# A change to a kernel

A Trainium2 kernel in raw Bass. Each change is traced through the code before it is run; then its result is given, and at the end why.

## The inputs

From the reference program:

~~~python
D_MODEL = 1024
BATCH = 1
SEQ = 256
DEPTH = 1
M_HEADS = 4
M_HEAD_DIM = 128
M_WIDTH = M_HEADS * M_HEAD_DIM
M_CONV = 4
M_CHUNK = 64
A_HEADS = 8
A_HEAD_DIM = 64
A_WIDTH = A_HEADS * A_HEAD_DIM
MOBA_BLOCK = 256
MOBA_TOPK = 3
Q_BLOCK = 64
ROPE_THETA = 10000.0
D_FF = ((8 * D_MODEL + 3 * 256 - 1) // (3 * 256)) * 256
N_MOD = 6
IN_SPLITS = (M_WIDTH, M_WIDTH, M_WIDTH, M_WIDTH, M_HEADS, M_HEADS, A_WIDTH, A_WIDTH, A_WIDTH, D_MODEL, D_MODEL)
D_IN = 4 * M_WIDTH + 2 * M_HEADS + 3 * A_WIDTH + 2 * D_MODEL
F_GATE_OFFSET = 4 * M_WIDTH + M_HEADS
RMS_EPS = 1e-6
DEPTH_2 = 2
N_MEM = 256
EPS = 1e-6
A_WIDTH_2 = 512
CONV_WIDTH = 3
POOL_WINDOWS = (2, 4, 8, 16)
POOL_GROUP = 128
B_WIDTH = 512
C_HEADS = 8
C_LATENT = 128
C_HEAD_DIM = 64
IDX_HEADS = 8
IDX_DIM = 64
DSA_TOPK_MAX = 256
Q_BLOCK_2 = 128
REL_BUCKETS = 32
REL_MAX_DIST = 128
D_HEADS = 4
D_KEY = 128
D_VAL = 128
CHUNK = 64
X_HEADS = 4
X_HEAD_DIM = 256
N_KEYS = 128
N_EXPERTS = 16384
PEER_HEADS = 8
PEER_TOPK = 16
def setup_inputs(seed=0):
    out = dict(first_inputs(seed))
    for name, value in second_inputs(seed + 1).items():
        if name != "x":
            out[name + "_2"] = value
    return out
def setup_inputs(seed=0):
    import zlib
    import numpy as np
    out = dict(_drawn_inputs(seed))
    spreads = {}
    factors = {'norm1_g': 7.333,
     'norm2_g': 4.44,
     'conv_b': 8.0,
     'm_norm_g': 7.896,
     'even_pool_scale_2': 3.864,
     'odd_kv_norm_2': 8.0,
     'odd_hg_norm_2': 8.0,
     'mem_norm_2': 8.0,
     'xattn_norm_2': 8.0,
     'peer_norm_2': 5.382,
     'final_norm_2': 2.826}
    for name, (base, spread) in spreads.items():
        noise = np.random.default_rng([zlib.crc32(name.encode()), seed]).standard_normal(out[name].shape)
        drawn = base * np.exp(spread * noise) if base else spread * noise
        out[name] = jnp.asarray(drawn.astype(out[name].dtype))
    for name, factor in factors.items():
        out[name] = (out[name] * factor).astype(out[name].dtype)
    return out
~~~

## The kernel

This version passes the check below. Parts that the changes do not touch are left out, as marked.

~~~python
from contextlib import ExitStack
import numpy as np
import concourse.bass as bass
from concourse import mybir
ALU = mybir.AluOpType
ACT = mybir.ActivationFunctionType
AXX = mybir.AxisListType.X
F32 = mybir.dt.float32
U32 = mybir.dt.uint32
I32 = mybir.dt.int32
F32R = mybir.dt.float32r
P = 128
S = 256
NT = S // P
D = 1024
KD = D // P
BLK = 512
# ... lines 18 to 20 left out
MH, MDH, MW = 4, 128, 512
AH, ADH, AW = 8, 64, 512
DFF = 2816
NF = DFF // P
# ... lines 25 to 29 left out
XH, XDH = 4, 256
# ... lines 31 to 33 left out
PARTS = 4
# ... lines 35 to 50 left out
CONST = {}
# ... lines 52 to 63 left out
class Plan:
    def __init__(self):
        self.first, self.fills, self.banks, self.former = {}, [], [], []
        self.marks, self.taken = 0, {"vector": 0, "scalar": 0}
        self.at, self.held, self.filled_last = 0, set(), {}
    def add(self, stage, n=1, taker="vector", marks=None, hold=False):
        self.first[stage] = len(self.fills), self.marks
        for i in range(n):
            while self.at in self.held or hold and i == 0 and (self.at == 7 or self.at + 1 in self.held):
                self.at = (self.at + 1) % 8
            if not hold:
                self.taken[taker] += 1
            self.banks.append(self.at)
            self.former.append(self.filled_last.get(self.at))
            self.filled_last[self.at] = len(self.fills)
            if hold:
                self.held.add(self.at)
            self.at = (self.at + 1) % 8
            self.fills.append((self.marks + (i + 1 if marks is None else marks), taker, self.taken[taker]))
        self.marks += n if marks is None else marks
    def release(self, stage):
        first = self.first[stage][0]
# ... lines 86 to 89 left out
    def mark(self, stage, i=0):
        return self.fills[self.first[stage][0] + i][0]
    def bank(self, stage, i=0):
        return self.banks[self.first[stage][0] + i]
    def before(self, stage, i=0):
        n = self.former[self.first[stage][0] + i]
        return None if n is None else self.fills[n][1:]
    def took(self, stage, i=0):
        return self.fills[self.first[stage][0] + i][1:]
# ... lines 99 to 103 left out
def units_of(plan, name, n, between={}):
    plan.add(f"{name}_s0")
    plan.add(f"{name}_s1")
    for u in range(n):
# ... lines 108 to 117 stand in the diff
        p.add(f"{name}.{c}", taker="scalar")
    p.add(f"o_cT.{c}", taker="scalar")
# ... lines 120 to 173 left out
def make_plan():
# ... lines 175 to 179 left out
    p.add("ada", taker="scalar")
    p.add("z_qk", 4)
    p.add("z_gate")
    p.add("z_n", 10)
    p.add("a_T", 4)
# ... lines 185 to 204 stand in the diff
    p.add("T4", 4)
    p.add("e_pv", 2)
# ... lines 207 to 211 left out
    p.add("e_out", 4)
# ... lines 213 to 217 left out
    p.release("p_v3")
    return p
# ... lines 220 to 229 stand in the diff
    t += [("x_k1", 1), ("x_k1", 3), ("x_v1", 1), ("x_v1", 3)]
    for c in (2, 3):
        t += [(f"o_{name}.{c}", 0) for name in ("ik", "hf", "hi", "hg", "hq", "iq")]
        t += [(f"{name}.{c}", i) for name in ("o_ql", "o_out") for i in range(2)]
        t += [(f"{name}.{c}", i) for name in ("x_q", "x_o") for i in range(2)]
        t += [(f"p_q{n}.{c}", 0) for n in range(PH // 2)]
    return t
def weights_in_order(tiles):
    order, seen = [], {}
    for stage, i in tiles:
        name = stage.split(".")[0]
# ... lines 241 to 248 stand in the diff
    weight_no = weights_in_order(tiles)
    tile_no = {}
    for n, (stage, _) in enumerate(tiles):
        tile_no.setdefault(stage, n)
    with ExitStack() as ctx:
# ... lines 254 to 257 left out
        X = sb("X", [P, NT, D])
        H = sb("H", [P, NT, D])
        ht_at = nc.sbuf_base
        HT_hi = sb("HT_hi", [P, KD, S], F32R)
        HT_lo = sb("HT_lo", [P, KD, S], F32R)
# ... lines 263 to 268 stand in the diff
        const = sb("const", [P, NCONST])
        small = sb("small", [P, NSMALL])
# ... lines 271 to 276 left out
        def area(at, *shape):
            n = int(np.prod(shape))
            v = arena[:, at:at + n]
            if len(shape) == 1:
                return v
            names = "abc"[:len(shape)]
            return v.rearrange(f"p ({' '.join(names)}) -> p {' '.join(names)}", **dict(zip(names[1:], shape[1:])))
        def stat(at, *shape):
            n = int(np.prod(shape))
            v = st[:, at:at + n]
            if len(shape) == 1:
                return v
            names = "abc"[:len(shape)]
            return v.rearrange(f"p ({' '.join(names)}) -> p {' '.join(names)}", **dict(zip(names[1:], shape[1:])))
# ... lines 291 to 293 left out
        ident, flip, ones = (named_cols(const, CONST, n) for n in ("ident", "flip", "ones"))
        tri = named_cols(const, CONST, "tri")
        causal = named_cols(const, CONST, "causal").rearrange("p (t s) -> p t s", t=NT)
        freq, iota = named_cols(const, CONST, "freq"), named_cols(const, CONST, "iota")
        mod = area(0, 6, D)
        b_rows = area(6144, 8 + 5 * BLK)
        Z = area(8712, NT, 5 * BLK)
        ada_sum = area(8712, 4, 512)
        MV, MO, AQ, AV = 0, 512, 1024, 2048
        qk_raw = area(13832, 8, S + 3)
# ... lines 304 to 316 stand in the diff
        e_pvn = area(2048, NT, 512)
        e_u = area(3072, 4, S)
# ... lines 319 to 323 left out
        HT = area(2048, KD, P)
        p_g = area(3072, NT, SEL)
        p_half, p_tanh, p_w = (area(3328 + SEL * i, SEL) for i in range(3))
        rows_a = area(17024, 3, 2 * D)
        rows_b = nc.alloc_sbuf_tensor_at("rows_b", [P, 3, 2 * D], F32, offset=wl_at)
# ... lines 329 to 379 left out
        o_scr = area(13328, 2, 512)
        o_probs = [area(14352, 512), area(16400, 512)]
# ... lines 382 to 389 stand in the diff
        took = {"vector": sem("vector_took"), "scalar": sem("scalar_took")}
        part_landed = [sem(f"part_landed{i}") for i in range(RAW_RING)]
# ... lines 392 to 394 left out
        def S_(name):
            if name not in named:
                named[name] = sem(name)
            return named[name]
        class Steps:
            def __init__(self, eng, own, name):
                self.eng, self.own, self.name, self.count = eng, S_(own), name, {}
            def __call__(self, ins, signal=None):
# ... lines 403 to 405 left out
                self.eng.wait_ge(s, self.count[id(s)])
# ... lines 407 to 411 left out
            def all(self):
                self.eng.wait_ge(self.own, self.count[id(self.own)])
            def free(self, ins, stage, i=0, wait=True):
                who, n = plan.took(stage, i)
                assert who == self.name
                ins.then_inc(took[who], 1)
                if wait:
                    self.eng.wait_ge(took[who], n)
        def filled(eng, stage, i=0):
            eng.wait_ge(pe_filled, plan.mark(stage, i))
            return banks[:, plan.bank(stage, i), :]
        def after(eng, stage, i=0):
            who, n = plan.took(stage, i)
# ... lines 425 to 435 stand in the diff
            used.append([("part_used", n_signals + part + 1) if part < with_signal else (None, last) for part in range(PARTS)])
            n_signals += with_signal
        split = [n for n, (stage, i) in enumerate(tiles) if is_split(stage, i)]
        def wait_used(eng, n, part):
            name, count = used[n][part]
            eng.wait_ge(S_(name) if name else pe_filled, count)
        def wait_landed(eng, n, part):
            slot, turn = (PARTS * n + part) % RAW_RING, (PARTS * n + part) // RAW_RING
            eng.wait_ge(part_landed[slot], 16 * (turn + 1))
            return W[:, slot, :]
# ... lines 446 to 464 left out
        def _(sp):
# ... lines 466 to 469 left out
            def next_gain(m, read):
                sp.wait_ge(S_("h_ready"), read)
                n, slot = gain_loads[m]
                row(gain[:, slot, :], "norm", n * D, D).then_inc(S_(f"late_gain_in{slot}"), 16)
            def load_keys(l):
                sp.dma_start(p_keys[l].rearrange("p a b -> p (a b)"), io["keys"][l]).then_inc(S_("keys_in"), 16)
            def load_masks(c):
                sp.wait_ge(pe_filled, plan.mark(f"p_s3.{c - 1}"))
                sp.wait_ge(S_("lists_ready"), PH)
                sp.dma_start(h_mask.rearrange("p a b -> p (a b)"), io["masks"]).then_inc(S_("masks_in"), 16)
            def tables(stage, i):
                if (stage, i) == ("x_o", 1):
                    sp.wait_ge(pe_filled, plan.mark("e_out", 3))
# ... lines 483 to 503 left out
                elif i == 0 and stage in ("x_o.2", "x_o.3"):
                    c = int(stage[-1])
                    sp.wait_ge(pe_filled, plan.mark(f"o{c}_s3"))
# ... lines 507 to 533 left out
        def _(po):
# ... lines 535 to 538 left out
            po.dma_start(rel_sb[:], io["rel_bias"]).then_inc(S_("rel_in"), 16)
            po.dma_start(onehot, io["onehot"]).then_inc(S_("onehot_in"), 16)
            po.dma_start(pos_i[:], io["pos"]).then_inc(S_("pos_in"), 16)
            po.wait_ge(S_("h0T_split"), 2)
            po.dma_start(small[:], io["small"]).then_inc(S_("small_in"), 16)
            row(b_rows, "gate_b", 0, 8 + 5 * BLK).then_inc(S_("b_rows_in"), 16)
            after(po, "bias_rows")
            po.dma_start(bias_scratch, rb_sb).then_inc(S_("scratch_written"), 16)
            row(mod[:, 2:, :].rearrange("p a b -> p (a b)"), "ada_b", 2 * D, 4 * D).then_inc(S_("ada_b_rest_in"), 16)
            row(gain[:, 1, :], "norm", D, D).then_inc(S_("gain_in1"), 16)
            row(area(0, 2 * D), "b_g").then_inc(S_("b_g_in"), 16)
            lows = [SPLIT_RING]
            po.wait_ge(S_("lo_made"), SPLIT_RING)
            def low(stage, i=None):
                first = tile_no[stage]
                count = sum(st == stage for st, _ in tiles) if i is None else 1
                for n in range(first + (i or 0), first + (i or 0) + count):
                    skipped = SPLIT_RING if n == tile_no["z_qk"] else 0
                    assert parts_before(n) + skipped == lows[0]
                    for part in range(skipped, PARTS):
                        slot = lows[0] % SPLIT_RING
                        lows[0] += 1
                        po.wait_ge(S_("hi_made"), lows[0])
                        po.tensor_tensor(W_lo[:, slot, :], W[:, (PARTS * n + part) % RAW_RING, :],
                                         W_hi[:, slot, :].bitcast(F32), ALU.subtract).then_inc(S_("lo_made"), 1)
            low("z_qk")
            low("z_n")
            po.wait_ge(S_("m_row_free"), 1)
            row(m_row, "m_norm").then_inc(S_("m_row_in"), 16)
# ... lines 568 to 579 stand in the diff
            low("ff_u0")
            load_gain(3)
            for i in range(1, NF // 2):
                low(f"ff_u{i}")
                if i == 5:
                    load_gain(4)
            low("down")
            po.wait_ge(pe_filled, plan.mark("down", 3))
            po.dma_start(e_mat.rearrange("p a b -> p (a b)"), io["pool_mat"]).then_inc(S_("mat_in"), 16)
            low("x_k0")
            low("x_v0")
# ... lines 591 to 597 left out
            for c, (l, t) in enumerate(CHAINS):
                for j in range(SEL):
                    n, slot, turn = row_of(c, j)
                    if j % (2 * PK) == 0:
                        po.wait_ge(S_("eid_ready"), c * (PH // 2) + j // (2 * PK) + 1)
                    if n >= RING and on_vector(n - RING):
                        po.wait_ge(S_("row_added"), added(n - RING + 1))
                    elif n >= RING:
                        po.wait_ge(rows_done, n - RING + 1 - added(n - RING + 1))
# ... lines 607 to 610 left out
        def _(pe):
            def claim(stage, i=0):
                b = plan.before(stage, i)
                if b:
                    pe.wait_ge(took[b[0]], b[1])
                return banks[:, plan.bank(stage, i), :]
            def busy(stage, n):
                bank = claim(stage)
                at, width = CONST["causal"]
                for _ in range(n):
                    pe.matmul(bank, ident, const[:, at:at + width], start=True, stop=True)
            def raw(n, part):
                return wait_landed(pe, n, part).rearrange("p (k n) -> p k n", k=2)
            def product(n, fills, act, one=None, ready=None):
# ... lines 625 to 628 left out
                for part in range(PARTS) if one is None else [one]:
# ... lines 630 to 650 left out
                    if part < PARTS - 1:
                        mm.then_inc(S_("part_used"), 1)
# ... lines 653 to 672 left out
            def natural(stage, n_tiles, act=None, first=None, at=0):
                first = tile_no[stage] if first is None else first
                for n in range(n_tiles):
                    product(first + n, [(stage, at + 2 * n + t, [(slice(0, BLK), slice(0, BLK), cols_at(t * P, P), False)])
                                        for t in range(NT)], act)
            def attend(name, units, scores, n_keys, base, between={}):
                def score(u):
                    mm = scores(u, claim(f"{name}_s{u}"))
                    mm.then_inc(pe_filled, 1)
                score(0)
                score(1)
                for u, (p, t) in enumerate(units):
# ... lines 685 to 692 stand in the diff
                        after(pe, f"{name}_s{u}")
                    else:
                        pe.wait_ge(S_("probs_ready"), base + u + 1)
                    bank = claim(f"{name}_t{u}")
                    kt = n_keys(t)
                    for h in range(2):
                        for s in range(kt):
                            mm = pe.transpose(bank[:, (h * NT + s) * P:(h * NT + s + 1) * P],
                                              probs[:, u % 2, h * S + s * P:h * S + (s + 1) * P], ident)
                    mm.then_inc(pe_filled, 1)
# ... lines 703 to 740 left out
            def dense(stage, i, blocks, hooks=(1, 3)):
                n = tile_no[stage] + i
                bank = claim(stage, i)
                for part in range(PARTS):
# ... lines 745 to 751 left out
                    mm.then_inc(pe_filled if part == PARTS - 1 else S_("part_used"), 1)
# ... lines 753 to 762 left out
            def turn_norm(c, n, t):
# ... lines 764 to 766 left out
                turn(stage, [H[:, t, b * P:(b + 1) * P] for b in range(KD)])
                feed()
# ... lines 769 to 775 stand in the diff
                    for j in range(2):
                        k = 2 * part + j
                        mm = pe.matmul(bank, c_rep[:, k, :], w[:, j, :], start=(k == 0), stop=(k == KD - 1))
                    mm.then_inc(pe_filled if part == PARTS - 1 else S_("part_used"), 1)
            pe.wait_ge(S_("const_in"), 16)
            busy("ada_r0", 3)
            def ada_row(i):
                bank = claim(f"ada_r{i}")
                for part in range(PARTS):
                    w = raw(tile_no[f"ada_r{i}"], part)
# ... lines 786 to 788 left out
                    mm.then_inc(pe_filled if part == PARTS - 1 else S_("part_used"), 1)
# ... lines 790 to 803 left out
            for i in range(4):
                if i % 2 == 0:
                    after(pe, f"ada_r{i}")
                else:
                    pe.wait_ge(S_("ada_summed"), PARTS * (i // 2 + 1))
# ... lines 809 to 835 left out
            pe.matmul(bank[:, 4:8], ones, lf[:, 0, :], start=False, stop=True).then_inc(pe_filled, 1)
            pe.wait_ge(S_("g_ready"), 1)
            for p in range(2):
                bank = claim(f"m_g{p}")
                for h in range(2):
                    for t in range(NT):
                        g = gcol[:, t, 2 * p + h:2 * p + h + 1]
                        mm = pe.transpose(bank[:, h * S + t * P:h * S + (t + 1) * P], g.to_broadcast([P, P]), ident)
                mm.then_inc(pe_filled, 1)
            pe.wait_ge(S_("qk_ready"), 1)
            m_units = [(p, t) for p in range(2) for t in range(NT)]
            def m_scores(u, bank):
                p, t = m_units[u]
                for h in range(2):
# ... lines 850 to 856 stand in the diff
            after(pe, "a_T", 3)
            a_units = [(p, t) for p in range(4) for t in range(NT)]
            def a_scores(u, bank):
                p, t = a_units[u]
                for h in range(2):
                    b, q = place_of(2 * p + h, ADH)
# ... lines 863 to 892 stand in the diff
            for i in range(NF // 2):
# ... lines 894 to 902 stand in the diff
                for part in range(n_parts):
                    q = parts_before(tile_no["down"] + i) + part
                    pe.wait_ge(S_("lo_made"), q + 1)
                    hi, lo = W_hi[:, q % SPLIT_RING, :], W_lo[:, q % SPLIT_RING, :]
                    k = PARTS * (i % 2) + part
                    for t in range(NT):
                        for c in range(2):
                            for m, (x, w) in enumerate(((HT_hi, hi), (HT_lo, hi), (HT_hi, lo))):
                                mm = pe.matmul(banks[:, plan.bank("down", 2 * c + t), :], x[:, k, t * P:(t + 1) * P],
                                               w[:, c * BLK:(c + 1) * BLK], start=(i + part + m == 0),
                                               stop=(PARTS * i + part == NF - 1 and m == 2))
                    mm.then_inc(pe_filled if part == n_parts - 1 else S_("part_used"), 1)
# ... lines 915 to 950 left out
                    product(tile_no["e_out"] + n, fills, e_yT, part)
# ... lines 952 to 1112 left out
            def one_tile(n, stage, i, blocks, last):
                bank = claim(stage, i)
                for part in range(PARTS):
# ... lines 1116 to 1124 left out
                    elif last:
                        mm.then_inc(S_("part_used"), 1)
# ... lines 1127 to 1169 left out
                        one_tile(tile_no["x_o"] + n, "x_o", 2 * n + t,
                                 [(slice(0, BLK), slice(0, BLK), cols_at(t * P, P), False)], t == 1)
# ... lines 1172 to 1213 left out
                        product(tile_no["x_k1"] + n, fills, memT, part)
# ... lines 1215 to 1220 left out
                        product(tile_no["x_v1"] + n, fills, memT, part)
# ... lines 1222 to 1233 left out
        def _(act):
            step = Steps(act, "scalar_step", "scalar")
            highs = [0]
            def high(stage, first=0, end=PARTS, i=0):
                n = tile_no[stage] + i
                for part in range(first, end):
                    q = highs[0]
                    assert q == parts_before(n) + part, (stage, i, part)
                    highs[0] += 1
                    if q >= SPLIT_RING:
                        former = split[(q - SPLIT_RING) // PARTS]
                        wait_used(act, former, (q - SPLIT_RING) % PARTS)
                        if tiles[former] == ("down", 5):
                            act.wait_ge(S_("lo_made"), q - SPLIT_RING + 1)
                    act.activation(W_hi[:, q % SPLIT_RING, :], wait_landed(act, n, part), ACT.Copy).then_inc(S_("hi_made"), 1)
# ... lines 1249 to 1260 left out
            def attend(name, units, scale, PT, n_keys, base, sums):
                def probabilities(u):
                    p, t = units[u]
                    act.wait_ge(S_("smax_ready"), base + u + 1)
                    for h in range(2):
                        hd = 2 * p + h
                        step(act.activation(probs[:, u % 2, h * S:(h + 1) * S], scrA[:, u % 2, h * S:(h + 1) * S], ACT.Exp,
                                            bias=stat(612 + 2 * (u % 2) + h, 1), scale=scale,
                                            accum_out=sums[:, t, hd:hd + 1]), "probs_ready" if h else None)
                probabilities(0)
                for u, (p, t) in enumerate(units):
                    if u + 1 < len(units):
                        probabilities(u + 1)
                    leave(name, u, p, t, PT, n_keys)
# ... lines 1275 to 1336 left out
            for i in range(4):
# ... lines 1338 to 1340 left out
                act.activation(HT_hi[p], h0T[p], ACT.Copy).then_inc(S_("hT_hi"), 1)
# ... lines 1342 to 1359 left out
            m_units = [(p, t) for p in range(2) for t in range(NT)]
            for u, (p, t) in enumerate(m_units):
# ... lines 1362 to 1365 left out
                if u:
                    leave("m", u - 1, *m_units[u - 1], PT1, lambda t: t + 1)
            leave("m", 3, *m_units[3], PT1, lambda t: t + 1)
            act.wait_ge(S_("m_stab_ready"), 1)
# ... lines 1370 to 1383 stand in the diff
            high("w_out", i=1)
            high("ff_u0", 0, 2)
            norm(1, X, lambda t: after(act, "w_out", 2 + t))
            high("ff_u0", 2, 3)
            high_T("T1")
            high("ff_u0", 3)
            for i in range(NF // 2):
                if i + 1 < NF // 2:
                    high(f"ff_u{i + 1}", 0, 3)
# ... lines 1393 to 1402 left out
            for i in range(6):
                act.wait_ge(pe_filled, plan.mark(f"ff_u{NF // 2 - 1}") if i < 2 else plan.first["down"][1] + i - 1)
# ... lines 1405 to 1412 left out
            for b in range(2):
                act.wait_ge(pe_filled, plan.first["down"][1] + 5 + b)
# ... lines 1415 to 1437 left out
            def odd(c, t):
# ... lines 1439 to 1466 left out
                def decay(n):
                    bank = filled(act, f"h_d{n}.{c}")
                    if n >= 3:
                        act.wait_ge(pe_filled, plan.mark(f"h_s{n - 3}.{c}" if n > 3 or t else f"h_s1.{c}"))
# ... lines 1471 to 1538 left out
            def cross_probs(c, p, out, bias, sums):
                act.wait_ge(S_("x_max_ready"), 2 * c + p + 1)
                bank = filled(act, f"x_s.{c}", p)
                for h in range(2):
                    w = slice(h * S, (h + 1) * S)
                    ins = act.activation(out[:, p, w], bank[:, w], ACT.Exp, bias=stat(bias + 2 * p + h, 1),
                                         scale=XDH ** -0.5, accum_out=stat(sums + 2 * p + h, 1))
# ... lines 1546 to 1553 left out
            def joint():
# ... lines 1555 to 1594 left out
                act.wait_ge(pe_filled, plan.mark("x_v1", 3))
# ... lines 1596 to 1633 left out
        def _(v):
            step = Steps(v, "vector_step", "vector")
            def tt(out, a, b, op, signal=None):
                step(v.tensor_tensor(out, a, b, op), signal)
            def ts(out, a, s1, op0, s2=None, op1=None, signal=None):
                step(v.tensor_scalar(out, a, s1, s2, op0, op1) if op1 else v.tensor_scalar(out, a, s1, None, op0), signal)
            def stt(out, a, s, b, op0, op1, signal=None, accum=None):
                step(v.scalar_tensor_tensor(out=out, in0=a, scalar=s, in1=b, op0=op0, op1=op1, accum_out=accum), signal)
# ... lines 1642 to 1659 left out
            def gain_of(n):
                v.wait_ge(S_(f"gain_in{n % 2}"), 16 * ((n + 1) // 2))
                return gain[:, n % 2, :]
# ... lines 1663 to 1685 left out
            def take_blocks(stage, n, dst, scale=None, first=0):
                for i in range(first, first + n):
                    bank = filled(v, stage, i).rearrange("p (b t) -> p b t", b=2)
# ... lines 1689 to 1695 stand in the diff
                    if u >= 2:
                        v.wait_ge(S_("probs_ready"), self_base[0] + u - 1)
                    if mask is None:
                        ins = v.tensor_copy(out, bank)
                    else:
                        ins = v.tensor_tensor(out, bank, mask(t).unsqueeze(1).to_broadcast([P, 2, S]), ALU.add)
                    step.free(ins, f"{name}_s{u}")
# ... lines 1703 to 1712 stand in the diff
                n = out.shape[-1] // width
                bank = filled(v, stage, i)
# ... lines 1715 to 1718 left out
                step.free(v.tensor_tensor(out.rearrange("p (h d) -> p h d", h=n), bank.rearrange("p (h d) -> p h d", h=n),
                                          stat(640 - 8, n).unsqueeze(2).to_broadcast([P, n, width]), ALU.mult), stage, i)
            def head_norm(x, heads, squares, tmp, t):
                tt(tmp, x, x, ALU.mult)
# ... lines 1723 to 1734 left out
            def sum_ada(i):
                acc = ada_sum[:, 2 * i + 1, :]
# ... lines 1737 to 1752 left out
            shift, scale = stat(448, KD), stat(456, KD)
# ... lines 1754 to 1773 left out
            def first_low(part):
                v.wait_ge(S_("hi_made"), part + 1)
                step(v.tensor_tensor(W_lo[:, part, :], W[:, (PARTS * tile_no["z_qk"] + part) % RAW_RING, :],
# ... lines 1777 to 1783 left out
            modulated(2)
            modulated(3)
# ... lines 1786 to 1797 stand in the diff
                bank = filled(v, "z_qk", i)
                step(v.tensor_scalar(qk_raw[:, 2 * i, 3:], bank[:, 0:S], bq[:, 2 * i:2 * i + 1], None, ALU.add))
# ... lines 1800 to 1804 left out
            step.free(v.tensor_tensor(gates, bank[:, 0:16].rearrange("p (t g) -> p t g", t=NT),
                                      b_rows[:, 0:8].unsqueeze(1).to_broadcast([P, NT, 8]), ALU.add), "z_gate")
            absf = stat(32, NT, 4)
            stt(absf, gates[:, :, 4:8], -1.0, gates[:, :, 4:8], ALU.mult, ALU.max, "absf_ready")
# ... lines 1809 to 1861 left out
            m_units = [(p, t) for p in range(2) for t in range(NT)]
# ... lines 1863 to 1876 left out
            for u, (p, t) in enumerate(m_units):
# ... lines 1878 to 1881 left out
                if u >= 2:
                    v.wait_ge(pe_filled, plan.mark(f"m_t{u - 2}"))
                for h in range(2):
# ... lines 1885 to 1888 left out
                    if h:
                        step.free(ins, f"m_s{u}")
# ... lines 1891 to 1902 stand in the diff
            stt(den, den, -1.0, den, ALU.mult, ALU.max)
            v.wait_ge(S_("m_floor_ready"), 1)
            tt(den, den, floor, ALU.max)
# ... lines 1906 to 1908 left out
            for t in range(NT):
                bank = filled(v, "m_pv", t)
                step.free(v.tensor_tensor(hm[:, t, :].rearrange("p (h d) -> p h d", h=MH),
                                          bank.rearrange("p (h d) -> p h d", h=MH),
                                          den[:, t, :].unsqueeze(2).to_broadcast([P, MH, MDH]), ALU.mult), "m_pv", t)
# ... lines 1914 to 1917 left out
            for t in range(NT):
                x = hm[:, t, :]
                tt(x.rearrange("p (h d) -> p h d", h=MH), x.rearrange("p (h d) -> p h d", h=MH),
# ... lines 1921 to 1952 stand in the diff
                bank = filled(v, f"ff_u{i}")
                f = fT[:, 2 * i:2 * i + 2, :].rearrange("p a b -> p (a b)")
                step.free(v.tensor_tensor(f, bank, silu_g[:, i % 2, :], ALU.mult), f"ff_u{i}")
                if i == 3:
                    norm(2, mem_in, gain_of(2))
                if i == 7:
                    take_T("T2", memT)
            for i in range(6):
# ... lines 1961 to 1966 stand in the diff
            def take_mem_keys(l):
                take_blocks(f"x_k{l}", 4, x_kT)
# ... lines 1969 to 2050 left out
            def norm1(c, n, t, signal="h_ready"):
                if n < 7:
                    g = gain_of(n)
                else:
                    slot, count = gain_turn[norm_gain[c, n] if n < 10 else 6]
                    v.wait_ge(S_(f"late_gain_in{slot}"), count)
# ... lines 2057 to 2063 left out
            def odd(c, t):
# ... lines 2065 to 2120 left out
                score, work, mask = o_score[:, 0:n_keys], o_work[:, 0:n_keys], o_mask[:, 0:n_keys]
# ... lines 2122 to 2194 left out
                def add(i):
                    xs = X[:, i % 2, i // 2 * BLK:(i // 2 + 1) * BLK]
                    step.free(v.tensor_tensor(xs, filled(v, "x_o", i), xs, ALU.add), "x_o", i)
# ... lines 2198 to 2226 left out
            def top_heads(c, n, work):
# ... lines 2228 to 2232 left out
                cut = [slice(h * S, (h + 1) * S) for h in range(2)]
# ... lines 2234 to 2292 left out
def constants():
# ... lines 2294 to 2296 left out
        at, n = CONST[name]
# ... lines 2298 to 2322 left out
    for h in LEVELS[1:]:
# ... lines 2324 to 2326 left out
        masks.append(np.where(second[None], (a >= m) & (a <= x), (a > x) & (a < m)))
        masks.append((r[:, None] // (2 * h) == r[None] // (2 * h)) & ~second[:, None] & second[None])
    masks = np.concatenate([m.astype(f) for m in masks], 1)
    return {"const": const, "onehot": onehot, "pool_mat": pool_mat, "masks": masks}
def lay_out(a):
    def std(w):
        k = w.shape[0] // P
        return w.reshape(k, P, w.shape[1]).transpose(1, 0, 2).reshape(P, -1)
    def cut(w):
        return [std(w[:, c:c + BLK]) for c in range(0, w.shape[1], BLK)]
    w_in = a["w_in"][0]
# ... lines 2338 to 2354 stand in the diff
    t += kv[0] + [e[3], e[0], e[1], e[2]] + cut(np.roll(a["even_w_out_2"][0], -512, 0))
    wi = a["odd_w_in_2"][0]
    for l in range(2):
        if l:
# ... lines 2359 to 2361 left out
            t.append(std(np.concatenate([wi[:, c0:c0 + CR], wi[:, iw0:iw0 + 8], ik, ik,
                                         np.zeros((D, BLK - 264), np.float32)], 1)))
            hq, hf, hi, hg = cut(wi[:, h0:h0 + 2048])
            t += [hf, hi, hg, hq] + cut(wi[:, iq0:iq0 + 512]) + cut(wi[:, 0:1024])
# ... lines 2366 to 2398 left out
~~~

## The check

Each version is built for the chip and then run in the instruction-level simulator with its race detector on. The run must end, and the outputs must be finite and agree with the reference within bounds. A version can fail by a data race, a semaphore race, a deadlock, NaN or inf, wrong values, a read of memory that it has not written, or a refusal by the build. The simulator fills memory that was never written with NaN and refuses most reads of bytes that still belong to an earlier tile. The race detector takes semaphore waits and drains, with what follows from them, as order. Queue order serves between TensorE's matmuls and transposes, except in the row-tile case below; on another engine it does not order a compute instruction's write after an earlier compute instruction's read, whatever the distance. It also counts as data races, when nothing orders them, two engines on one PSUM bank and 32-partition quadrant, reads included; two matmuls from different row tiles of one tiling mode into one bank and quadrant; and two Pool instructions in which different Q7 cores both read or both write the same 16 partitions, the cores being counted from each operand's start partition. A wait on an engine's compute instruction covers its earlier compute instructions. Most reads of SBUF or PSUM bytes last written under another tensor's name are refused, padding included.

## Change 1, to the kernel above

~~~diff
--- before.py
+++ after.py
@@ -108,10 +108,13 @@
         if u + 2 < n:
             plan.add(f"{name}_s{u + 2}")
         for i in between.get(u, ()):
-            plan.add(f"ada{i}")
+            plan.add(f"gate{i}")
         plan.add(f"{name}_t{u}", taker="scalar")
-ADA_IN_M = {0: [4], 1: [5], 2: [6], 3: [7]}
-ADA_IN_A = {0: [8], 2: [9], 4: [10], 6: [11]}
+GATE_IN_M = {0: [0], 1: [1], 2: [2], 3: [3]}
+GATE_IN_A = {0: [4], 2: [5], 4: [6], 6: [7]}
+SUMMED = range(4, 10)
+PARTS_IN_M = [2, 2, 2, 4]
+PARTS_IN_A = {1: 2, 3: 2, 5: 2, 7: 4}
 def chain(p, c, t):
     p.add(f"T7.{c}", 2, "scalar")
     for name in ("o_ik", "o_hf", "o_hi"):
@@ -185,20 +188,27 @@
     p.add("m_cum")
     p.add("m_g0")
     p.add("m_g1")
-    units_of(p, "m", 4, ADA_IN_M)
+    units_of(p, "m", 4, GATE_IN_M)
     p.add("m_pv", NT)
-    units_of(p, "a", 8, ADA_IN_A)
+    units_of(p, "a", 8, GATE_IN_A)
     p.add("a_pv", NT)
+    for i in SUMMED[:3]:
+        p.add(f"ada{i}")
     p.add("y_T", 4)
-    p.add("merge", 16)
+    p.add("merge0", 4)
+    for i in SUMMED[3:]:
+        p.add(f"ada{i}")
+    p.add("merge1", 4)
     p.add("mg_T", 4)
     p.add("w_out", 4)
+    p.add("ada10")
     p.add("T1", 4)
     for i in range(NF // 2):
         p.add(f"ff_g{i}", taker="scalar")
         p.add(f"ff_u{i}")
         if i == 7:
             p.add("T2", 4)
+    p.add("ada11")
     p.add("down", 4, marks=6)
     p.add("x_k0", 4)
     p.add("x_v0", 4, "scalar")
@@ -220,10 +230,9 @@
 def tiles_in_order():
     t = [("ada_r0", 0), ("ada", 0), ("ada_r2", 0), ("ada", 1)]
     t += [("z_qk", 1), ("z_qk", 3)] + [("z_n", 2 * i + 1) for i in range(5)]
-    t += [(f"ada{i}", 0) for i in range(4, 12)]
-    for c in range(2):
-        t += [("merge", 8 * c + 1), ("merge", 8 * c + 3), ("merge", 8 * c + 7)]
-    t += [("w_out", 1), ("w_out", 3)] + [(f"ff_u{i}", 0) for i in range(NF // 2)]
+    t += [("gate1", 0), ("sum4", 0), ("gate3", 0), ("sum5", 0), ("sum6", 0), ("gate5", 0), ("sum7", 0), ("gate7", 0)]
+    t += [("sum8", 0), ("sum9", 0), ("merge0", 3), ("merge1", 3)]
+    t += [("w_out", 1), ("w_out", 3), ("ada10", 0)] + [(f"ff_u{i}", 0) for i in range(NF // 2)] + [("ada11", 0)]
     t += [("down", i) for i in range(6)] + [("x_k0", 1), ("x_k0", 3), ("x_v0", 1), ("x_v0", 3)]
     t += [("e_pv", 1), ("e_u", 1), ("e_c", 1), ("e_b", 1), ("e_out", 1), ("e_out", 3)]
     t += [("x_q", 1), ("x_q", 3), ("x_o", 1), ("x_o", 3), ("p_q0.1", 0), ("p_q1", 1), ("p_q2", 1), ("p_q3", 1)]
@@ -241,8 +250,8 @@
         order.append(seen.setdefault((name, name[0:2] in ("x_", "p_") and stage[-2:] in (".2", ".3"), i), len(seen)))
     return order
 def is_split(stage, i):
-    return not (stage.startswith("ada") or stage.startswith("p_q") or "." in stage or
-                stage in ("e_out", "x_o", "x_k1", "x_v1") or stage == "merge" and i % 8 == 7)
+    return not (stage.startswith(("ada", "sum", "gate", "merge", "p_q")) or "." in stage or
+                stage in ("e_out", "x_o", "x_k1", "x_v1"))
 def build(nc, io):
     plan = make_plan()
     tiles = tiles_in_order()
@@ -263,6 +272,7 @@
         W = sb("W", [P, RAW_RING, PW])
         wl_at = nc.sbuf_base
         W_hi = sb("W_hi", [P, SPLIT_RING, PW], F32R)
+        lo_at = nc.sbuf_base
         W_lo = sb("W_lo", [P, SPLIT_RING, PW], F32R)
         gain = sb("gain", [P, 2, D])
         cols = sb("cols", [P, NCOL])
@@ -304,13 +314,13 @@
         aT = area(13832, 8, S)
         qkT = area(15904, 8, S)
         yT = area(15904, 8, S)
-        h0T = area(17952, KD, S)
         PT1 = area(17952, 8, NT, S)
         scrA = area(22048, 2, 512)
         probs = area(23072, 2, 512)
         rope_t = area(17952, 4, 512)
         m_row = area(22048, MW)
-        sg = area(17952, 4, 512)
+        sg = nc.alloc_sbuf_tensor_at("sg", [P, 8, 512], F32, offset=ht_at)
+        part_sums = nc.alloc_sbuf_tensor_at("part_sums", [P, len(SUMMED), 512], F32, offset=lo_at)
         fT = area(8712, NF, S)
         silu_g = area(14344, 2, 512)
         memT = area(0, KD, S)
@@ -382,8 +392,9 @@
         o_score, o_work, o_mask = (area(15376 + S * i, S) for i in range(3))
         onehot = arena[0:BUCKETS, 22048:22560]
         rb_sb = arena[0:8, 22560:23072]
-        c_rep = gain[:, 0, :].rearrange("p (k n) -> p k n", k=KD)
+        c_rep = area(20000, KD, P)
         x_kT = sb("x_kT", [P, 8, S])
+        h0T = x_kT
         x_vs = [area(14976, NT, D), area(0, NT, D)]
         mem_in = area(15368, NT, D)
         pe_filled = sem("pe_filled")
@@ -425,11 +436,12 @@
             eng.wait_ge(took[who], n)
         used, n_signals = [], 0
         for n, (stage, i) in enumerate(tiles):
-            if stage == "ada":
-                used.append([("ada_summed", PARTS * i + part + 1) for part in range(PARTS)])
+            if stage == "ada" or stage.startswith("sum"):
+                before = i if stage == "ada" else 2 + int(stage[3:]) - SUMMED[0]
+                used.append([("ada_summed", PARTS * before + part + 1) for part in range(PARTS)])
                 continue
             last = plan.first["down"][1] + i + 1 if stage == "down" else plan.mark(stage, i)
-            if stage == "merge" and i % 8 == 7:
+            if stage.startswith("merge"):
                 used.append([(None, last - 1)] * 2 + [(None, last)] * 2)
                 continue
             with_signal = 1 if (stage, i) == ("down", 5) else PARTS - 1
@@ -568,12 +580,10 @@
             def load_gain(n):
                 po.wait_ge(S_("h_ready"), NT * (n - 1))
                 row(gain[:, n % 2, :], "norm", n * D, D).then_inc(S_(f"gain_in{n % 2}"), 16)
-            po.wait_ge(pe_filled, plan.mark("ada11"))
             load_gain(2)
-            for i in (0, 1, 3, 4):
-                low("merge", i)
+            po.wait_ge(pe_filled, plan.mark("ada9"))
             low("w_out", 0)
-            po.wait_ge(pe_filled, plan.mark("merge", 15))
+            po.wait_ge(pe_filled, plan.mark("merge1", 3))
             po.dma_start(mem_in, io["mem"].rearrange("b (t p) d -> p (b t) d", p=P)).then_inc(S_("mem_in"), 16)
             low("w_out", 1)
             po.wait_ge(S_("h_ready"), 2 * NT)
@@ -685,8 +695,7 @@
                     if u + 2 < len(units):
                         score(u + 2)
                     for i in between.get(u, ()):
-                        pe.wait_ge(S_("c_ready"), 1)
-                        ada(i)
+                        gate(i)
                     if (name, u) == ("a", 0):
                         busy("a_t0", 4)
                     if base is None:
@@ -769,7 +778,23 @@
                 after(pe, stage, 1)
             causal_keys = lambda t: t + 1
             all_keys = lambda t: NT
+            def gate(i):
+                n, t = tile_no[f"gate{i // 2 * 2 + 1}"], i % 2
+                bank = claim(f"gate{i}")
+                for part in range(PARTS):
+                    w = raw(n, part)
+                    for j in range(2):
+                        k = 2 * part + j
+                        mm = pe.matmul(bank, h0T[:, k, t * P:(t + 1) * P], w[:, j, :], start=(k == 0), stop=(k == KD - 1))
+                    if part == PARTS - 1:
+                        mm.then_inc(pe_filled, 1)
+                    elif t:
+                        mm.then_inc(S_("part_used"), 1)
+            def over_partitions(i):
+                pe.wait_ge(S_("ada_summed"), PARTS * (2 + i - SUMMED[0] + 1))
+                pe.matmul(claim(f"ada{i}"), ones, part_sums[:, i - SUMMED[0], :], start=True, stop=True).then_inc(pe_filled, 1)
             def ada(i):
+                pe.wait_ge(S_("c_ready"), 1)
                 bank = claim(f"ada{i}")
                 for part in range(PARTS):
                     w = raw(tile_no[f"ada{i}"], part)
@@ -850,7 +875,7 @@
                     mm = pe.matmul(bank[:, h * S:(h + 1) * S], qkT[:, 2 * p + h, t * P:(t + 1) * P],
                                    qkT[:, 4 + 2 * p + h, :], start=True, stop=True)
                 return mm
-            attend("m", m_units, m_scores, causal_keys, None, ADA_IN_M)
+            attend("m", m_units, m_scores, causal_keys, None, GATE_IN_M)
             for t in range(NT):
                 weighted("m_pv", t, t, range(MH), PT1, lambda h, s: Z[:, s, MV + h * MDH:MV + (h + 1) * MDH], MDH,
                          causal_keys, "m_t3")
@@ -863,30 +888,35 @@
                     mm = pe.matmul(bank[:, h * S:(h + 1) * S], aT[q, b, t * P:(t + 1) * P], aT[q, 4 + b, :],
                                    start=True, stop=True)
                 return mm
-            attend("a", a_units, a_scores, causal_keys, 0, ADA_IN_A)
+            attend("a", a_units, a_scores, causal_keys, 0, GATE_IN_A)
             for t in range(NT):
                 weighted("a_pv", t, t, range(AH), PT1, lambda h, s: Z[:, s, AV + h * ADH:AV + (h + 1) * ADH], ADH,
                          causal_keys, "a_t7", slot=head_of)
+            for i in SUMMED[:3]:
+                over_partitions(i)
             transposes("y_T", [lambda t, b=b: Z[:, t, MO + b * P:MO + (b + 1) * P] for b in range(8)],
                        lambda t: after(pe, "a_pv", 1))
             after(pe, "y_T", 3)
             for c in range(2):
-                n = tile_no["merge"] + 3 * c
-                natural("merge", 2, first=n, at=8 * c)
+                n = tile_no[f"merge{c}"]
                 for j in range(4):
                     t, m = j // 2, j % 2
-                    bank = claim("merge", 8 * c + 4 + j)
+                    bank = claim(f"merge{c}", j)
                     for k in range(4):
-                        w = raw(n + 2, 2 * m + k // 2)[:, k % 2, :]
+                        w = raw(n, 2 * m + k // 2)[:, k % 2, :]
                         mm = pe.matmul(bank, yT[:, 4 * m + k, t * P:(t + 1) * P], w, start=(k == 0), stop=(k == 3))
                     mm.then_inc(pe_filled, 1)
+                if c == 0:
+                    for i in SUMMED[3:]:
+                        over_partitions(i)
             busy("mg_T", 1)
             transposes("mg_T", [lambda t, b=b: H[:, t, b * P:(b + 1) * P] for b in range(KD)],
                        lambda t: pe.wait_ge(S_("merged_ready"), 4))
             busy("w_out", 2)
             after(pe, "mg_T", 3)
             natural("w_out", 2)
-            busy("T1", 12)
+            ada(10)
+            busy("T1", 1)
             norm_T(1)
             busy("ff_g0", 2)
             after(pe, "T1", 3)
@@ -894,9 +924,9 @@
                 product(tile_no[f"ff_u{i}"], [two_blocks(f"ff_g{i}", 0, 0), two_blocks(f"ff_u{i}", 0, 2 * P)], None)
                 if i == 7:
                     norm_T(2)
+            ada(11)
             for i in range(4):
                 claim("down", i)
-            busy("down", 4)
             for i in range(6):
                 pe.wait_ge(S_("f_split"), i + 1)
                 n_parts = min(PARTS, NF - PARTS * i)
@@ -1370,14 +1400,9 @@
             step(act.activation(stat(80, 8), stat(80, 8), ACT.Exp, scale=-1.0), "m_floor_ready")
             a_units = [(p, t) for p in range(4) for t in range(NT)]
             attend("a", a_units, ADH ** -0.5, PT1, lambda t: t + 1, 0, stat(272, NT, 8))
-            high("merge")
-            high("merge", i=1)
             for c in range(2):
-                after(act, "merge", 8 * c + 3)
-                step(act.activation(sg, sg, ACT.Sigmoid), "gate_ready")
-                if c == 0:
-                    high("merge", i=3)
-                    high("merge", i=4)
+                after(act, f"gate{4 * c + 3}")
+                step(act.activation(sg[:, 4 * c:4 * c + 4, :], sg[:, 4 * c:4 * c + 4, :], ACT.Sigmoid), "gate_ready")
             high("w_out", 0, 3)
             high_T("mg_T")
             high("w_out", 3)
@@ -1689,7 +1714,7 @@
                     out = dst[:, 2 * i:2 * i + 2, :]
                     ins = v.tensor_copy(out, bank) if scale is None else v.tensor_scalar(out, bank, scale, None, ALU.mult)
                     step.free(ins, stage, i, wait=(i == first + n - 1))
-            def softmax_max(name, units, mask, scale, between={}):
+            def softmax_max(name, units, mask, scale, between={}, parts={}):
                 for u, (p, t) in enumerate(units):
                     bank = filled(v, f"{name}_s{u}").rearrange("p (h s) -> p h s", h=2)
                     out = scrA[:, u % 2, :].rearrange("p (h s) -> p h s", h=2)
@@ -1703,10 +1728,11 @@
                     step(v.tensor_reduce(stat(616, 2), out, AXX, ALU.max))
                     ts(stat(612 + 2 * (u % 2), 2), stat(616, 2), -scale, ALU.mult, signal="smax_ready")
                     for i in between.get(u - 2, ()):
-                        take_ada(f"ada{i}", 0, i)
+                        take_gate(i)
+                    sum_parts(parts.get(u, 0))
                 for u in (len(units) - 2, len(units) - 1):
                     for i in between.get(u, ()):
-                        take_ada(f"ada{i}", 0, i)
+                        take_gate(i)
                 self_base[0] += len(units)
             self_base = [0]
             def take_weighted(stage, i, out, sums, width, ready=None):
@@ -1786,12 +1812,27 @@
             split_h0(2)
             split_h0(3)
             first_low(2)
-            step(v.tensor_copy(c_rep, stat(620, 8).unsqueeze(2).to_broadcast([P, KD, P])), "c_ready")
             modf = mod.rearrange("p a b -> p (a b)")
             def take_ada(stage, i, n):
                 m = modf[:, n * BLK:(n + 1) * BLK]
                 bank = filled(v, stage, i)
                 step.free(v.tensor_tensor(m, bank, m, ALU.add), stage, i)
+            b_g = area(0, 2, D)
+            def take_gate(i):
+                step.free(v.tensor_tensor(sg[:, i, :], filled(v, f"gate{i}"), b_g[:, i // 2 % 2, i // 4 * BLK:(i // 4 + 1) * BLK],
+                                          ALU.add), f"gate{i}")
+            summed = [0]
+            def sum_parts(count):
+                for q in range(summed[0], summed[0] + count):
+                    i, part = q // PARTS, q % PARTS
+                    acc = part_sums[:, i, :]
+                    w = wait_landed(v, tile_no[f"sum{SUMMED[i]}"], part).rearrange("p (k n) -> p k n", k=2)
+                    if part == 0:
+                        ts(acc, w[:, 0, :], stat(620, 1), ALU.mult)
+                    else:
+                        stt(acc, w[:, 0, :], stat(620 + 2 * part, 1), acc, ALU.mult, ALU.add)
+                    stt(acc, w[:, 1, :], stat(621 + 2 * part, 1), acc, ALU.mult, ALU.add, "ada_summed")
+                summed[0] += count
             step(v.memset(qk_raw[:, :, 0:3], 0.0))
             bq = named_cols(cols, COLS, "b_qk")
             for i in range(4):
@@ -1891,12 +1932,13 @@
                     else:
                         step(ins)
                 if u == 2:
-                    v.wait_ge(S_("ada_b_rest_in"), 16)
+                    v.wait_ge(S_("b_g_in"), 16)
                 if u >= 2:
-                    for i in ADA_IN_M[u - 2]:
-                        take_ada(f"ada{i}", 0, i)
-            for i in ADA_IN_M[2] + ADA_IN_M[3]:
-                take_ada(f"ada{i}", 0, i)
+                    for i in GATE_IN_M[u - 2]:
+                        take_gate(i)
+                sum_parts(PARTS_IN_M[u])
+            for i in GATE_IN_M[2] + GATE_IN_M[3]:
+                take_gate(i)
             step(v.memset(junk_v[:, 0:1], 0.0), "m_row_free")
             floor = stat(80, NT, 4)
             tt(floor, cum, negM, ALU.subtract, "m_stab_ready")
@@ -1921,32 +1963,36 @@
                    stat(104, NT, 4)[:, t, :].unsqueeze(2).to_broadcast([P, MH, MDH]), ALU.mult)
                 tt(x, x, m_row, ALU.mult)
                 tt(Z[:, t, MO:MO + MW], x, Z[:, t, MO:MO + MW], ALU.mult)
+            sum_parts(2)
             a_units = [(p, t) for p in range(4) for t in range(NT)]
-            softmax_max("a", a_units, lambda t: causal[:, t, :], ADH ** -0.5, ADA_IN_A)
-            stt(mod[:, 4, :], mod[:, 4, :], 1.0, gain_of(1), ALU.add, ALU.mult)
+            softmax_max("a", a_units, lambda t: causal[:, t, :], ADH ** -0.5, GATE_IN_A, PARTS_IN_A)
             sums = stat(272, NT, 8)
             for t in range(NT):
                 by_head = sums[:, t, :].rearrange("p (a b c) -> p a c b", b=2, c=2)
                 take_weighted("a_pv", t, Z[:, t, AQ:AQ + AW], by_head, ADH)
+            v.wait_ge(S_("ada_b_rest_in"), 16)
+            for i in SUMMED[:3]:
+                take_ada(f"ada{i}", 0, i)
             take_T("y_T", yT)
-            v.wait_ge(S_("b_g_in"), 16)
-            b_g = area(0, 2, D)
+            sum_parts(2)
+            step(v.tensor_copy(c_rep, stat(620, 8).unsqueeze(2).to_broadcast([P, KD, P])), "c_ready")
             for c in range(2):
-                for j in range(4):
-                    bank = filled(v, "merge", 8 * c + j)
-                    step.free(v.tensor_tensor(sg[:, j, :], bank, b_g[:, j // 2, c * BLK:(c + 1) * BLK], ALU.add),
-                              "merge", 8 * c + j)
                 v.wait_ge(S_("gate_ready"), c + 1)
                 for t in range(NT):
                     h = H[:, t, c * BLK:(c + 1) * BLK]
                     for m in range(2):
-                        i = 8 * c + 4 + 2 * t + m
-                        bank = filled(v, "merge", i)
-                        step.free(v.tensor_tensor(sg[:, 2 * m + t, :], bank, sg[:, 2 * m + t, :], ALU.mult), "merge", i)
-                    tt(h, sg[:, t, :], sg[:, 2 + t, :], ALU.add, "merged_ready")
+                        i = 2 * t + m
+                        bank, gate = filled(v, f"merge{c}", i), sg[:, 4 * c + 2 * m + t, :]
+                        step.free(v.tensor_tensor(gate, bank, gate, ALU.mult), f"merge{c}", i)
+                    tt(h, sg[:, 4 * c + t, :], sg[:, 4 * c + 2 + t, :], ALU.add, "merged_ready")
+                if c == 0:
+                    for i in SUMMED[3:]:
+                        take_ada(f"ada{i}", 0, i)
             split_T("mg_T")
+            stt(mod[:, 4, :], mod[:, 4, :], 1.0, gain_of(1), ALU.add, ALU.mult)
             add_to_x("w_out", mod[:, 2, :])
             norm(1, X, mod[:, 4, :], mod[:, 3, :])
+            take_ada("ada10", 0, 10)
             split_T("T1")
             for i in range(NF // 2):
                 after(v, f"ff_g{i}")
@@ -1961,6 +2007,7 @@
                 split_S(fT[:, 4 * i:4 * i + 4, :] if i < 5 else fT[:, 4 * i:4 * i + 2, :], PARTS * (i % 2), "f_split")
             for b in range(2):
                 split_S(memT[:, 4 * b:4 * b + 4, :], 4 * b, "mem_split")
+            take_ada("ada11", 0, 11)
             add_to_x("down", mod[:, 5, :])
             norm(3, X, gain_of(3), dst=X)
             norm(4, X, gain_of(4))
@@ -2338,17 +2385,18 @@
     o = MW * 4 + 2 * MH
     ada = cut(a["ada_w"][0])
     kv = [cut(w) for w in a["xattn_wkv_2"]]
-    t = ada[:4] + cut(w_in[:, 0:2 * MW]) + cut(w_in[:, 2 * MW:4 * MW]) + cut(w_in[:, o:o + 3 * AW]) + ada[4:]
+    t = ada[:4] + cut(w_in[:, 0:2 * MW]) + cut(w_in[:, 2 * MW:4 * MW]) + cut(w_in[:, o:o + 3 * AW])
     g = o + 3 * AW
+    gate_0, gate_2, gate_1, gate_3 = cut(w_in[:, g:g + 2 * D])
+    t += [gate_0, ada[4], gate_1, ada[5], ada[6], gate_2, ada[7], gate_3, ada[8], ada[9]]
     for c in range(2):
-        t.append(std(w_in[:, g + c * BLK:g + (c + 1) * BLK]))
-        t.append(std(w_in[:, g + D + c * BLK:g + D + (c + 1) * BLK]))
         t.append(np.concatenate([std(a["p_mlstm"][0][:, c * BLK:(c + 1) * BLK]),
                                  std(a["p_moba"][0][:, c * BLK:(c + 1) * BLK])], 1))
-    t += cut(a["w_out"][0])
+    t += cut(a["w_out"][0]) + [ada[10]]
     for i in range(NF // 2):
         c = slice(2 * P * i, 2 * P * (i + 1))
         t.append(std(np.concatenate([a["w_gate"][0][:, c], a["w_up"][0][:, c]], 1)))
+    t.append(ada[11])
     down = np.concatenate([a["w_down"][0], np.zeros((2 * P, D), np.float32)], 0)
     t += [std(down[4 * P * i:4 * P * (i + 1)]) for i in range(6)]
     e = cut(a["even_w_in_2"][0])
~~~

### Trace

1. Hunks in order.
 - Plan: `ada{i}` in the m/a units becomes `gate{i}`; ada4–6 follow a_pv, ada7–9 sit between merge0 and merge1, ada10 follows w_out, ada11 precedes down.
 - Tiles, `is_split`: gate1/3/5/7 and sum4–9 are added; merge has two tiles.
 - Buffers: `sg` goes to `ht_at` (over HT_hi/HT_lo), `part_sums` to `lo_at` (over W_lo), `c_rep` to `area(20000)`, and `h0T` becomes `x_kT`.
 - `used`: sum tiles are freed by `ada_summed`; merge by fill marks.
 - Pool: `load_gain(2)` loses a wait; `low("w_out",0)` waits for ada9.
 - PE: `gate`, `over_partitions`, c_ready moved into `ada`, fewer `busy`.
 - Act: sigmoid by halves of `sg`, no merge highs.
 - Vector: `take_gate`, `sum_parts`, new order of takes.
 - `lay_out`: weights reordered.

2. Does the weight order match the tile order? `t += [gate_0, ada[4], gate_1, ada[5], ada[6], gate_2, ada[7], gate_3, ada[8], ada[9]]` against gate1, sum4, gate3, sum5, sum6, gate5, sum7, gate7, sum8, sum9. The cut gives m0c0, m0c1, m1c0, m1c1, bound to gate_0, gate_2, gate_1, gate_3. Tile gate3 therefore holds m1c0; gates 2 and 3 land in `sg[2]`, `sg[3]`, read as `4*c+2*m+t` with c=0, m=1. `b_g[:, i // 2 % 2, i // 4 * BLK...]` gives m=1, c=0. Tile gate5 holds m0c1, gate 4 has m=0, c=1. Tile totals: 8+6=14 before, 4+6+2+2=14 after. They agree.

3. Is the sum right? Part p holds k=2p and 2p+1; the scalars are `stat(620+2p)` and `stat(621+2p)`, the same eight columns that `c_rep` broadcasts. Part 0 initialises `acc` by `ts`, so nothing unwritten is read. `ones` then adds over partitions into every row. Counts: 2+2+2+4=10 in m, 2 before a, 2+2+2+4=10 in a, 2 after y_T: 24 = 6×4.
 The columns must now survive through a. Printed uses nearby are 612–615, 616–617 and `stat(632, n)`; none touches 620–627. Uses in the omitted lines cannot be seen.

4. `ada_summed`: tiles ada0 and ada1 give 8. For sum4 `before`=2, so part 0 is 9; `over_partitions(4)` waits 4·3=12, sum4 complete. `over_partitions(9)` waits 32, the last signal. Only Vector raises it, through waited steps in order. No other increment can meet those waits.

5. `part_used` must rise in tile order on PE. gate0 gives none; gate1 gives 3 for parts 0–2, and part 3 rests on `plan.mark("gate1")`. PE runs gate1 at m u=1, gate3 at m u=3, gate5 at a u=2, gate7 at a u=6, then w_out, ada10, ff, ada11, down: the tile order. Parts read by gate0 stay until gate1 signals. Merge: i=3, `last-1` is j=2's fill, the last reader of parts 0 and 1; `last` is j=3's.

6. Does Vector take in plan order? m: s0, s1, s2, gate0, s3, gate1, gate2, gate3. a: u=2 takes gate4 after s2, u=4 gate5, u=6 gate6, the tail gate7 after s7. Then a_pv, ada4–6, y_T, merge0, ada7–9, merge1, mg_T, w_out, ada10, T1; ada11 before down. Each matches the `taken` order.

7. Can the raw ring deadlock? RAW_RING is not printed. Number parts from gate1=0: g1 0–3, s4 4–7, g3 8–11, s5 12–15, s6 16–19, g5 20–23, s7 24–27, g7 28–31, s8 32–35, s9 36–39. With 8 slots, Vector at m u=3 wants part 17, which needs part 9, freed by gate3. gate3 needs banks formerly holding m_s2 and earlier, and m_t2, whose probabilities Vector gave before its u=2 sum. At a u=7 it wants 37, needing 29 from gate7; gate7's bank formerly held a_t2, and `smax_ready` is already at 8. With 6 slots, part 17 needs 11, again gate3. Merge0's parts 40–43 need 32–35, summed in a. Act's w_out highs come after its two sigmoids, so Vector is not held by them. No cycle.

8. `sg` over HT, 8·512·4=16384 bytes = two 8192-byte tensors. First write: gate0 at m u=2, after `filled` of m_s2, behind every z_n product on PE; matmuls complete in program order per the Trainium skill's TensorE page. Act's sigmoid waits `after(act, "gate3")`, then gate7; Vector waits `gate_ready`. HT_hi is rewritten for mg_T, whose transposes wait `merged_ready` 4, after the last `sg` read. Names follow writer to reader.

9. `part_sums`, 6·2048=12288 bytes. `rows_b` at `wl_at` takes 24576, which fits two 12288-byte rings, and the printed `first_low` reaches part 2; SPLIT_RING itself is omitted. First write comes after m_s0, past the W_lo reads by z_n. Refill: `po.wait_ge(pe_filled, plan.mark("ada9"))` follows the last PE read, and that read waited for all sums.

10. `c_rep` 20000–21024 lies in PT1 (17952–22048). It is written after y_T is filled, so a_pv's reads are complete. mem_in ends at 17416, fT at 14344, silu_g at 15368, scrA starts at 22048; `rows_a` covers it but its printed loads await `eid_ready`, far later. ada10 and ada11 wait `c_ready`.

11. `h0T` in `x_kT`: shape [P,8,256] equals [P,KD,S]. Gate operands are fp32 on both sides, as `yT` with raw weights. `x_kT` is next written from x_k0's fills, behind all gate reads. HT copies preceded z_n, so its writers are ordered before gate0.

12. Lost waits. `load_gain(2)` no longer waits for ada11; slot 0 no longer holds `c_rep`, and `h_ready` remains. gain 1 is read by the moved `stt` before norm(1) signals the `h_ready` that frees it. `b_g` is awaited at m u=2 before gate0; `ada_b_rest_in` before ada4. `mod[4]` is final after ada9, before the `stt`; `mod[5]` after ada11, before down.

13. Split counts: merge has left both `high` and `low`; `split` excludes it, so `parts_before` continues from z_n to w_out on both sides and the asserts hold. ada11's mark is inside `first["down"][1]`, from which Act's waits and `used` count.

14. No fault emerges. The riskiest new accesses are `part_sums` over W_lo, closed by the ada9 wait, and the longer life of `stat(620, 8)`, which printed lines leave intact. The forecast is a pass, with residual risk in omitted lines.

Verdict before the run: it passes the check (chance of passing: 84 in 100).

### Result

The version passed the check. It also gave the right result on a Trainium2 chip.

## Why change 1 passed

A near version deadlocked:

~~~text
DeadlockException: Deadlock detected!
simulate(): machine quiescent with 6 timeline(s) still parked — deadlock:
  Core 0: DVE waits for an instruction of its own.
  Core 0: DVE is stuck at I-15307 (EventSemaphore, just before kernel.py:1819): vector_took (Sem101) is 81 and must be >= 82. DVE I-15308 (TensorTensor, kernel.py:1819) would add 1, but comes 1 instruction after this wait, on the same engine; 106 more instructions would add to it.
  Core 0: SP is stuck at I-279 (DMACopy, kernel.py:538): lo_made (Sem122) is 39 and must be >= 40. PL I-1004 (TensorTensor, kernel.py:574) would add 1, but PL is stuck at it; 104 more instructions would add to it.
[cut]
~~~

From that version to this one:

~~~diff
--- before.py
+++ after.py
@@ -1993,6 +1993,6 @@
             add_to_x("w_out", mod[:, 2, :])
             norm(1, X, mod[:, 4, :], mod[:, 3, :])
+            take_ada("ada10", 0, 10)
             split_T("T1")
-            take_ada("ada10", 0, 10)
             for i in range(NF // 2):
                 after(v, f"ff_g{i}")
~~~

The change could most easily have broken in the order in which Vector takes PSUM fills. `Plan.add` numbers each take in plan order, those of held fills (`hold=True`) apart. `free` adds 1 to `took` and, unless told not to, waits for its own planned number. The code's rule is therefore that an engine must take its fills, held ones (`hold=True`) apart, in the order of its `plan.add` calls.

Here `p.add("ada10")` comes before `p.add("T1", 4)`, and `take_ada("ada10", 0, 10)` comes before `split_T("T1")`, so every number can be reached.

The near version had these two Vector calls swapped. T1's numbers still counted ada10's increment, which now came later in the same queue. The message shows this: `vector_took` is 81 and must reach 82, and the next addition is the TensorTensor one instruction after the wait, on the same engine. That TensorTensor is likely `take_ada`'s, and the wait the one on T1's last take; `split_T`'s body is not printed. The parked SP and PL entries are likely consequences, SP waiting for `lo_made` to reach 40 and PL held at the instruction that would add to it.

The passing version ran correctly in the simulator and, as a separate result, on the chip.

The trace in hindsight. The forecast was right. Step 6 decided it: it lists "w_out, ada10, T1; ada11 before down" and matches Vector's takes with the plan, which is exactly the order that the near version broke. It does not spell out that `free` would make Vector wait on its own later instruction.

Recounted: 14 tiles before and after, 24 sums, `ada_summed` 12 and 32, former banks of gate3 and gate7, and the byte sizes all hold.

Steps 3, 7 and 9 rested partly on left-out lines: other users of `stat(620, 8)`, `RAW_RING` and `SPLIT_RING`. The pass settles these doubts for the build as simulated, and the chip's right result agrees. Step 14 named `part_sums` as riskiest rather than take order.

To carry over. When fills are added or moved in a plan that numbers each engine's takes, list that engine's takes in program order against the `plan.add` order, held fills apart. A `free` that waits on a count including a later take of the same engine never returns.
